# A change to a kernel

A Trainium2 kernel in raw Bass. Each change is traced through the code before it is run; then its result is given, and at the end why.

## The inputs

From the reference program:

~~~python
D_MODEL = 1024
BATCH = 1
SEQ = 1024
DEPTH = 1
CHUNK = 64
Q_BLOCK = 128
SGU_CHUNK = 128
HEAD_DIM = 64
D_ATTN = D_MODEL // 2
N_ATTN_HEADS = D_ATTN // HEAD_DIM
D_SGU = D_MODEL // 2
SGU_GROUP_DIM = 64
N_SGU_GROUPS = D_SGU // SGU_GROUP_DIM
D_MIX = D_ATTN + D_SGU
D_IN = 3 * D_ATTN + N_ATTN_HEADS + 2 * D_SGU
D_FF = -(-8 * D_MODEL // (3 * 256)) * 256
EPS = 1e-6
CTX_LEN = 256
GRID_W = 64
N_HEADS = 16
N_KV_HEADS = 4
GROUP = N_HEADS // N_KV_HEADS
HEAD_DIM_2 = D_MODEL // N_HEADS
ATTN_WIDTH = N_HEADS * HEAD_DIM_2
KV_WIDTH = N_KV_HEADS * HEAD_DIM_2
WINDOW = 128
ROPE_BASE = 10000.0
CONV_WIDTH = D_MODEL
CONV_SIZE = 3
N_EXPERTS = 16
EXPERT_FF = D_MODEL
CAPACITY_FACTOR = 2
N_MOD = 6
IN_WIDTH = ATTN_WIDTH + 2 * KV_WIDTH + 3 * CONV_WIDTH + 2 * D_MODEL
NEG_INF = -1e30
_drawn_inputs = setup_inputs
def setup_inputs(seed=0):
    out = dict(first_inputs(seed))
    for name, value in second_inputs(seed + 1).items():
        if name != "x":
            out[name + "_2"] = value
    return out
def setup_inputs(seed=0):
    import zlib
    import numpy as np
    out = dict(_drawn_inputs(seed))
    spreads = {}
    factors = {'sgu_ln_g': 4.874,
     'sgu_ln_b': 8.0,
     'ctx_2': 20.699,
     'b_mod_2': 3.038,
     'norm1_g_2': 7.39,
     'attn_sink_2': 8.0,
     'norm2_g_2': 51.621,
     'final_norm_g_2': 7.518,
     'c_ctx_2': 5.181,
     'w_proj_attn_2': 3.121}
    for name, (base, spread) in spreads.items():
        noise = np.random.default_rng([zlib.crc32(name.encode()), seed]).standard_normal(out[name].shape)
        drawn = base * np.exp(spread * noise) if base else spread * noise
        out[name] = jnp.asarray(drawn.astype(out[name].dtype))
    for name, factor in factors.items():
        out[name] = (out[name] * factor).astype(out[name].dtype)
    return out
~~~

## The kernel

This version passes the check below. Parts that the changes do not touch are left out, as marked.

~~~python
from contextlib import ExitStack
import numpy as np
import concourse.bass as bass
from concourse import mybir
F32 = mybir.dt.float32
F32R = mybir.dt.float32r
U32 = mybir.dt.uint32
ALU = mybir.AluOpType
ACT = mybir.ActivationFunctionType
AX = mybir.AxisListType
KB = 256
EPS = 1e-6
NEG = -1.0e30
NT = 8
# ... lines 15 to 49 left out
class Marks:
    def __init__(self, new_sem):
        self.new_sem, self.sems, self.count, self.value = new_sem, {}, {}, {}
    def sem(self, name):
        name = SEM_OF.get(name, name)
        if name not in self.sems:
            self.sems[name] = self.new_sem("s_" + name.strip("~"))
# ... lines 57 to 62 left out
    def then_inc(self, sem, by):
        return self
class Engine:
    def __init__(self, name, e, marks):
        self.name, self.e, self.marks, self.seen = name, e, marks, {}
        self.turn, self.freed, self.kept = 0, [None] * 8, ()
    def did(self, name, *key):
        return self._counted(name, key, 1)
    def landed(self, name, *key):
        return self._counted(name, key, 16)
    def named(self, name, *key):
        self.marks.value[(name, *key)] = self.marks.counted(name)
# ... lines 75 to 79 left out
    def wait_ge(self, name, *key):
        m = self.marks
        if self.e is None:
            return
        value = m.value[(name, *key)] if key or name[-1] != "~" else m.counted(name)
        sem = m.sem(name)
        if self.seen.get(sem.name, 0) < value:
            self.e.wait_ge(sem, value)
            self.seen[sem.name] = value
# ... lines 89 to 95 left out
    def take(self, b, *freed_by):
        if self.freed[b]:
            self.wait_ge(*self.freed[b])
        self.freed[b] = freed_by
    def matmul(self, o, l, r, first, last, **k):
        return Unsent() if self.e is None else self.e.matmul(o, l, r, start=first, stop=last, **k)
    def transpose(self, o, i, ident):
        return Unsent() if self.e is None else self.e.transpose(o, i, ident)
    def activation(self, o, i, fn, **k):
        return Unsent() if self.e is None else self.e.activation(o, i, fn, **k)
    def tensor_tensor(self, o, a, b, op):
        return Unsent() if self.e is None else self.e.tensor_tensor(o, a, b, op)
# ... lines 108 to 110 left out
        return Unsent() if self.e is None else self.e.scalar_tensor_tensor(out=o, in0=a, scalar=s, in1=b, op0=op0, op1=op1)
    def tensor_tensor_reduce(self, **k):
        return Unsent() if self.e is None else self.e.tensor_tensor_reduce(**k)
# ... lines 114 to 131 left out
    def max(self, o, i):
        return Unsent() if self.e is None else self.e.max(o, i)
# ... lines 134 to 140 left out
        return Unsent() if self.e is None else self.e.dma_start(o, i, accum_op=ALU.add)
# ... lines 142 to 151 left out
def wrows(w, c0, n, k0=0, nk=8):
    return w[k0 * 128:(k0 + nk) * 128, c0:c0 + n].rearrange("(k p) n -> p k n", p=128)
def tile128(i):
    return slice(i * 128, (i + 1) * 128)
# ... lines 156 to 163 left out
):
    ctx = ExitStack()
    with ctx:
        def sb(name, shape, dt=F32):
# ... lines 168 to 170 left out
        x1_dram, x2_dram, xh_dram, xa_dram, y_dram, sa_dram, sc_dram = (
            nc.dram_tensor(f"{n}_scratch", [1024, 1024], F32, kind="Internal").ap()
# ... lines 173 to 188 left out
        ident = sb("ident", [128, 128])[:]
# ... lines 190 to 192 left out
        PS = ctx.enter_context(nc.psum_tensor("PS", [128, 8, 512], F32))
# ... lines 194 to 200 left out
        def ar(kb, *dims):
            return shaped(piece(AR0 + kb, int(np.prod(dims)), F32), dims)
# ... lines 203 to 212 left out
        def feat(w, c0, n=256, gain=None):
            WT.append(([(whole, wrows(w, c0, n))], 8, n, gain))
        def rows4(w, c0, k0, nk=4, gain=None):
# ... lines 216 to 226 left out
        for c0 in (128, 256, 384):
# ... lines 228 to 230 left out
        for c0 in (2056, 1544):
# ... lines 232 to 234 left out
        for c0 in (0, 512):
# ... lines 236 to 278 left out
        def w_split(n):
            _, nk, cols_, _ = WT[n]
            kb = 16 + 16 * (n % 2) if n < W_O2 + 2 else AR0 + 88 + 16 * (n - W_O2 - 2)
            s, lo = piece(kb, 4096, F32R), 2048 if nk * cols_ > 1024 else 1024
# ... lines 283 to 289 left out
        def w_high(act, n, k0=0, k1=8):
# ... lines 291 to 297 left out
            elif n >= 2:
                act.wait_ge(*w_done.get(n - 2, ("w_low", 0)))
# ... lines 300 to 306 left out
        def w_low(dve, n, k0=0, k1=8):
# ... lines 308 to 324 left out
        bank_of = {}
        def feat_group(pe, n, mt, h, rhs, sem, key, freed_by, ready=None):
            H, L = w_split(n)
            b = pe.bank(*freed_by)
            bank_of[(sem, *key)] = b
# ... lines 330 to 338 left out
        def tok_group(pe, n, i, k0, nk, K, lhs, sem, key, freed_by, wk0=0):
# ... lines 340 to 347 left out
        def ps(sem, *key):
            return PS[:, bank_of.get((sem, *key), 0), :]
        def turn4(pe, src, k0, m, sem, key, freed_by):
            b = pe.bank(*freed_by)
            bank_of[(sem, *key)] = b
# ... lines 353 to 399 left out
        def setup_pool(pool):
            pool.memset(ident, 0.0).then_inc(*pool.did("pool_order~"))
            pool.wait_ge("pool_order~")
            pool.affine_select(out=ident, in_=ident, compare_op=ALU.not_equal, fill=1.0, base=0,
                               pattern=[[-1, 128]], channel_multiplier=1).then_inc(*pool.did("masks", "ident"))
# ... lines 405 to 498 left out
        def setup_pe(pe):
            pe.wait_ge("masks", "ident")
# ... lines 501 to 504 left out
            pe.transpose(PS[:, 7, 128:136], bs[0:8, :], ident[0:8, 0:8]).then_inc(*pe.did("vec_turned"))
# ... lines 506 to 615 left out
        nms, rsum = sm(2, 16), sm(2, 16)
# ... lines 617 to 627 left out
        def scores(b):
            return PS[:, b:b + 2, :].rearrange("p a n -> p (a n)")
# ... lines 630 to 635 left out
        def qk1(pe, s):
# ... lines 637 to 643 left out
            for c0 in range(0, n, 512):
                wd = min(512, n - c0)
                for a in range(2):
                    hp = slice(64 * a, 64 * a + 64)
                    t = pe.matmul(PS[:, score_banks1(s, a)[c0 // 512], 0:wd], q[hp, tile128(i)], k[hp, c0:c0 + wd], True, True,
                                  skip_group_check=True)
# ... lines 650 to 1136 left out
        def mod_add(dve, q):
            c = q // 4
            dve.wait_ge(f"mod_raw{q % 2}", q)
            for k in range(2):
                for j in mod_rows(c):
                    s_ = cc[:, j, 2 * (q % 4) + k:2 * (q % 4) + k + 1]
                    if q % 4 + k == 0:
# ... lines 1144 to 1146 left out
                        dve.tensor_scalar(acc_of(c, j), mraw[q % 2][:, k, :], s_, None, ALU.mult).then_inc(*dve.did("mod_step", c, j))
                    else:
                        dve.wait_ge("mod_step", c, j)
                        dve.scalar_tensor_tensor(acc_of(c, j), mraw[q % 2][:, k, :], s_, acc_of(c, j), ALU.mult, ALU.add).then_inc(
# ... lines 1151 to 1241 left out
        def gu_high(act, c, P):
# ... lines 1243 to 1246 left out
            if P in ("P6", "P7", "P5", "P3"):
                act.wait_ge("gu_sum", c, {"P6": "S2", "P7": "S3", "P5": "S1", "P3": "S4"}[P])
            if m < 8:
                act.wait_ge(*w_done.get(W_O + 2 + m // 4, ("w_low", 0)))
# ... lines 1251 to 1261 left out
        def gu_sums(pool, c):
# ... lines 1263 to 1267 left out
            for S, P, a, b, op in (("S1", "P5", a21, a22, ALU.add), ("S2", "P6", S_of["S1"], a11, ALU.subtract),
# ... lines 1269 to 1273 left out
                if S == "S4":
                    pool.wait_ge("gu_sum", c, "S2")
# ... lines 1276 to 1357 left out
        hs = [tuple(rr(32 + 4 * j + a, 512) for a in (0, 2)) for j in range(4)]
# ... lines 1359 to 1391 left out
        def h_ring_load(sp, j):
# ... lines 1393 to 1397 left out
            sp.dma_start(h_slot[s_], h_block(b, t, 1)).then_inc(*sp.landed(f"h_in{s_}", "d", j))
        def w_ring_load(sp, j):
# ... lines 1400 to 1405 left out
            sp.dma_start(w_slot[s_], w_block(b, t, 1)).then_inc(*sp.landed(f"wd_in{s_}", "d", j))
# ... lines 1407 to 1410 left out
        ASIDE = [("S1", 0), ("S1", 1), ("S1", 2), ("S3", 0), ("S2", 0), ("S2", 1), ("S2", 2), ("T3", 0),
                 ("S3", 1), ("T3", 1), ("S3", 2), ("T3", 2)]
        SUM_AT = {("T1", 0): 4, ("T1", 1): 5, ("T1", 2): 11, ("S1", 0): 13, ("S1", 1): 17, ("S1", 2): 21, ("S3", 0): 25,
                  ("S2", 0): 28, ("S2", 1): 31, ("S2", 2): 34, ("T3", 0): 38, ("S3", 1): 42, ("T3", 1): 43,
                  ("S3", 2): 46, ("T3", 2): 47}
        places_aside = [dU3, shaped(piece(8, 2048, F32), (4, 512))]
        def aside_load(sp, S, c):
# ... lines 1418 to 1422 left out
            src = w_block("B12", t0, m) if S == "T3" else h_block({"S1": "A22", "S2": "A11", "S3": "A21"}[S], t0, m)
# ... lines 1424 to 1453 left out
        def down_sp(sp):
            sp.wait_ge("gu_acc", 21, "P7")
            for c, (t0, m) in enumerate(CHUNKS):
# ... lines 1457 to 1492 left out
        def ffn_pe(pe):
            gu_product(pe, 0, "P1")
            gu_product(pe, 1, "P1")
            pe.kept = early = (bank_of["gu_acc", 1, "P1"],)
# ... lines 1497 to 1501 left out
            pe.kept += (bank_of["gu_acc", 0, "P5"],)
# ... lines 1503 to 1505 left out
            pe.kept += (bank_of["gu_acc", 0, "P7"],)
# ... lines 1507 to 1521 left out
        def down_pe(pe):
            for P in DN_ORDER:
                added = P in ("P2", "P3")
                for t in range(11):
                    n = dn_step(P, t)
                    (ah, al), (bh, bl) = hs[n % 4], ws[n % 4]
                    pe.wait_ge("h_low", n, "B")
                    for i in range(4):
                        b = dn_bank(P, i)
                        if t == 0:
                            pe.take(b, *(("dn_s1", i) if P == "P1" else ("x2_half", DN_TAKEN[P], i)))
                        mm3(pe, PS[:, b, :], (ah[:, tile128(i)], al[:, tile128(i)]), (bh, bl), t == 0 and not added, t == 10,
                            **(dict(skip_group_check=True) if added else {})).then_inc(*pe.did("dn_acc", n, i))
                    if P == "P3" and 2 <= t < 6:
                        _, a, k0 = md_parts[t - 2]
                        pe.wait_ge("cx_shifted", a)
                        pe.turn = t - 2
                        turn4(pe, cx[:, a, :], k0, 4, "md_turned", ("c", a, k0), ("md_low", md_no["c", a, k0]))
            pe.turn = 0
# ... lines 1541 to 1574 left out
        def dn_source(n, x):
            P, t = DN_ORDER[n // 11], n % 11
            if x == "A":
                if P in ("P5", "P6", "P3"):
                    return s_all[:, t, :], added({"P5": "S1", "P6": "S2", "P3": "S4"}[P], t)
# ... lines 1580 to 1591 left out
        def dn_highs(act, n):
            for x, ring in (("A", hs), ("B", ws)):
# ... lines 1594 to 1603 left out
        def dn_lows(dve, n):
            for x, ring in (("A", hs), ("B", ws)):
# ... lines 1606 to 1616 left out
        def dn_sum(dve, S, c):
# ... lines 1618 to 1621 left out
            if S == "T1":
                v, ready = ring_rows(W_AT, "P1", w_ring, "wd_in", c)
                out_, a, b, op = tv, v, tv, ALU.subtract
                ready.append((CT_IN[c],))
            elif S == "S1":
                out_, a, b, op, ready = sv, sv, aside, ALU.add, []
            elif S == "S2":
# ... lines 1629 to 1741 left out
        def h2_mean(dve, h):
            s4 = slice(4 * h, 4 * h + 4)
# ... lines 1744 to 1845 left out
        def ffn_pool(pool):
# ... lines 1847 to 1861 left out
            for i in range(4, NT):
# ... lines 1863 to 1878 left out
        def down_pool(pool):
# ... lines 1880 to 1905 left out
            for i in range(4, NT):
# ... lines 1907 to 1910 left out
        kc, vc, v2, k2 = ar(128, 2, 256), ar(130, 2, 256), ar(132, 8, 256), ar(144, 2, 1024)
        cosT, sinT = ar(68, 1024), ar(72, 1024)
        SB = {"S1": ar(64, 4, 128), "S2": ar(66, 4, 128), "S3": ar(124, 4, 128), "S4": ar(126, 4, 128)}
# ... lines 1914 to 1920 left out
        md_no = {(*t, k0): 2 * n + k0 // 4 for n, t in enumerate(md_tiles) for k0 in (0, 4)}
# ... lines 1922 to 2004 left out
        def kc_pe(pe, mt):
            H, L = w_split(W_K2)
            b = pe.bank("kc_out_v" if mt else "kc_out_a")
            bank_of["kc_acc", mt] = b
# ... lines 2009 to 2014 left out
        def v2_pe(pe, n):
            H, L = w_split(W_V2)
            b = pe.bank(*v2_out(n))
            bank_of["v2_acc", n] = b
# ... lines 2019 to 2041 left out
        ST_SUM = {"P6": "S2", "P7": "S3", "P5": "S1", "P3": "S4"}
# ... lines 2043 to 2065 left out
        def st_sums(e, c):
            if c == NST or e.name != ("DVE" if c else "POOL"):
# ... lines 2068 to 2073 left out
            for S, P, a, b, op in (("S1", "P5", a21, a22, ALU.add), ("S2", "P6", SB["S1"], a11, ALU.subtract),
                                   ("S3", "P7", a11, a21, ALU.subtract), ("S4", "P3", a12, SB["S2"], ALU.subtract)):
                if c:
                    e.wait_ge("w_low", W_ST + c - 1, P)
                if S == "S2":
                    e.wait_ge(st_sum(c), c, "S1")
                if S == "S4":
                    e.wait_ge(st_sum(c), c, "S2")
                e.tensor_tensor(SB[S], a, b, op).then_inc(*e.did(st_sum(c), c, S))
        def st_high(act, c, P):
# ... lines 2084 to 2090 left out
            else:
                act.wait_ge(*w_done.get(W_K2 if ST_PLACE[P] >= 32 else W_V2, ("w_low", 0)))
# ... lines 2093 to 2107 left out
        def st_product(pe, c, P):
            H, L = st_split(P)
            Bh, Bl = XB[ST_B[P]]
            if P == "P2":
                bank_of["st_acc", c, P] = bank_of["st_acc", c, "P1"]
                pe.wait_ge("st_s1", c)
            elif P == "P3":
                bank_of["st_acc", c, P] = bank_of["st_acc", c, "P5"]
                pe.wait_ge("st_up", c, "22")
            else:
                bank_of["st_acc", c, P] = pe.bank(*{"P1": ("st_c11", c), "P6": ("st_up", c, "U2"), "P7": ("st_up", c, "U3"),
# ... lines 2119 to 2121 left out
            for k in range(4):
                t = mm3(pe, ps("st_acc", c, P), (H[:, k, :], L[:, k, :]), (Bh[:, k, :], Bl[:, k, :]),
                        k == 0 and P not in ("P2", "P3"), k == 3, **(dict(skip_group_check=True) if P in ("P2", "P3") else {}))
# ... lines 2125 to 2228 left out
        def conv_taps(dve, m, step):
            y = yb[m % 2]
            w0, w1, w2_ = (vecT[:, V_CW + 8 * s_ + m:V_CW + 8 * s_ + m + 1] for s_ in range(3))
# ... lines 2232 to 2279 left out
        def second_sp(sp):
            w_load(sp, W_ST)
            w_load(sp, W_ST + 1)
            for i in range(NT):
# ... lines 2284 to 2293 left out
            sp.dma_start(k2, q_dram[1024:1280, :].rearrange("(k p) n -> p k n", p=128)).then_inc(*sp.landed("k_in"))
# ... lines 2295 to 2305 left out
            for i in range(4, NT):
                q_load(sp, i)
        def second_pe(pe):
# ... lines 2309 to 2330 left out
            pe.kept = (bank_of["st_acc", 0, "P1"], bank_of["st_acc", 0, "P5"])
# ... lines 2332 to 2335 left out
            pe.kept = (bank_of["st_acc", 0, "P5"], bank_of["st_acc", 0, "P7"])
# ... lines 2337 to 2345 left out
            pe.turn = 0
        def second_act(act):
# ... lines 2348 to 2351 left out
            act.activation(kc[:, 0, :], ps("kc_acc", 0)[:, 0:256], ACT.Copy).then_inc(*act.did("kc_out_a"))
# ... lines 2353 to 2394 left out
            for c in range(1, NST):
# ... lines 2396 to 2410 left out
                if c == LAST:
                    for k in range(4):
                        y_high(act, 0, k)
# ... lines 2414 to 2417 left out
        def second_dve(dve):
# ... lines 2419 to 2430 left out
            dve.tensor_copy(kc[:, 1, :], ps("kc_acc", 1)[:, 0:256]).then_inc(*dve.did("kc_out_v"))
# ... lines 2432 to 2476 left out
            for c in range(1, NST):
# ... lines 2478 to 2512 left out
                if c == LAST:
                    y_low(dve, 0, 0)
                    y_low(dve, 0, 1)
                st_c12(dve, c)
        def second_pool(pool):
            pool.dma_start(sinkr, attn_sink_2[0].rearrange("a b -> (a b)").partition_broadcast(128)).then_inc(*pool.landed("sink_in"))
# ... lines 2519 to 2530 left out
            for c in range(NST):
# ... lines 2532 to 2542 left out
                if kind == "g":
                    gate_store(pool, j, *((0, 0) if c == 0 else (1, 1)))
                    gate_store(pool, j, *((1, 1) if c == 0 else (0, 0)))
                    if c == LAST:
                        mix_masks(pool)
                    gate_store(pool, j, 1, 0)
# ... lines 2549 to 2555 stand in the diff
        q2t = ar(0, 8, 8, 128)
        yl_raw = [ar(76, 8, 512), ar(92, 8, 512)]
        yl_of = [rr(76, 8, 512), rr(92, 8, 512)]
        yh_at = [64, 66, 124, 126, 108, 110, 112, 114, 116, 118, 120, 122, 68, 70, 72, 74]
        yh = [rr(kb, 512) for kb in yh_at]
        gs = [ar(57, 512), ar(59, 512)]
        pcb = [ar(140, 512), ar(142, 512)]
        NS2 = 64
        NFILL = 64
        def q2_of(i):
            return q2t[:, (i + 4) % 8]
        def q_load(sp, i):
            sp.dma_start(q2_of(i), q_dram[0:1024, tile128(i)].rearrange("(k p) n -> p k n", p=128)).then_inc(*sp.landed(f"q_in{i}"))
# ... lines 2569 to 2574 left out
        def y_high(act, h, k):
            act.wait_ge(f"y_back{h}")
            n = 8 * h + k
            if n < 4:
                act.wait_ge("w_low", W_ST + LAST)
            elif n < 12:
                act.wait_ge("st_acc", LAST, "P3")
            else:
                for x in range(4):
                    act.wait_ge(f"g_st{x}", 7)
            act.activation(yh_of(h, k), yl_raw[h][:, k, :], ACT.Copy).then_inc(*act.did("y_high", h, k))
        def y_low_of(h):
            return "y_low_p" if h else "y_low"
        def y_low(e, h, k):
            e.wait_ge("y_high", h, k)
            e.tensor_tensor(yl_of[h][:, k, :], yl_raw[h][:, k, :], yh_of(h, k).bitcast(F32), ALU.subtract).then_inc(
                *e.did(y_low_of(h), h, k))
        def y_parts(s):
            return [(n // 8, n % 8) for n in (2 * s + 4, 2 * s + 5)] if s < 6 else []
        def step2(s):
            i, pr, j = s // 8, s // 4 % 2, s % 4
            return i, pr, j, (8 * pr + j, 8 * pr + 4 + j)
        def keys2(i):
            return ["c0", "c1"] + list(range(max(0, i - 1), min(NT, i + 2)))
# ... lines 2599 to 2607 stand in the diff
            if n >= 2:
                sp.wait_ge("pc_out", n - 2)
            else:
                sp.wait_ge("st_acc", LAST, "P2")
                for x in range(4):
                    sp.wait_ge(f"g_st{x}", 7)
            sp.dma_start(gs[n % 2], sc_dram[tile128(n // 2), half512(n % 2)]).then_inc(*sp.landed(f"gl{n % 2}", "c", n))
        def mix_sp(sp):
            gs_load(sp, 0)
            gs_load(sp, 1)
            for j in range(8):
                gs_load(sp, 2 * j + 2)
# ... lines 2620 to 2651 stand in the diff
                for c in chunks2(s):
                    pe.wait_ge(*p2_out(s, c))
            pe.take(7, "o2_taken", g)
            ks = keys2(i)
            for n, j in enumerate(ks):
                for a in range(2):
                    vs = slice((2 * pr + a) * 64, (2 * pr + a + 1) * 64)
                    val = vc[:, int(j[1]), vs] if isinstance(j, str) else v2[:, j, vs]
                    rows = PT2[a][:, n, :] if n < 4 else PT5[:, a, :]
# ... lines 2661 to 2668 stand in the diff
            for j in range(4):
                t = pe.transpose(PS[:, b, tile128(j)], rspread[:, j, :], ident)
            t.then_inc(*pe.did("o2_sums", g))
        def fill_part(pe, p, k1):
            n, k = p // 4, 2 * (p % 4) + k1
            w, h = W_PC + n // 2, n % 2
            H, L = w_split(w)
            if k == 0:
                pe.take(6, "pc_out", n)
            pe.wait_ge("w_low", w)
            pe.wait_ge(y_low_of(h), h, k)
            t = mm3(pe, PS[:, 6, :], (H[:, k, :], L[:, k, :]), (yh_of(h, k), yl_of[h][:, k, :]), k == 0, k == 7)
            if k == 7:
                t.then_inc(*pe.did("pc_acc", n))
                w_done[w] = ("pc_acc", n)
        def mix_pe(pe):
            pe.wait_ge("k_in")
            pe.wait_ge(*v2_out(4))
            pe.wait_ge(*v2_out(5))
# ... lines 2688 to 2723 stand in the diff
                e.tensor_copy(p2_place(s, c), p).then_inc(*e.did("p2_out_v", s, c))
        def exp2(act, s, a):
            if s >= NS2:
                return
# ... lines 2728 to 2734 stand in the diff
            hs = slice(8 * (g % 2), 8 * (g % 2) + 8)
            act.wait_ge("sink_arg", g)
            act.activation(esk[:, hs], esk[:, hs], ACT.Exp).then_inc(*act.did("sink_exp", g))
        def o2_take(act, g):
            act.wait_ge("o2_acc", g)
            if g >= 2:
# ... lines 2741 to 2766 stand in the diff
            o2_take(act, 15)
        def max2(dve, s):
            i, pr, j, heads = step2(s)
# ... lines 2770 to 2785 stand in the diff
            dve.reciprocal(rinv[:, hs], rinv[:, hs]).then_inc(*dve.did("o2_rinv", g))
        def o2_normed(dve, g):
            dve.wait_ge("o2_taken", g)
            dve.wait_ge("o2_sums", g)
            dve.tensor_tensor(q2_of(g // 2)[:, 4 * (g % 2):4 * (g % 2) + 4, :], on[g % 2].rearrange("p (k n) -> p k n", n=128),
                              ps("o2_sums", g).rearrange("p (k n) -> p k n", n=128), ALU.mult).then_inc(*dve.did("o2_out", g))
        def pc_take(dve, n):
            dve.wait_ge("pc_acc", n)
            dve.wait_ge(f"gl{n % 2}", "c", n)
            if n >= 2:
                dve.wait_ge(f"pc_st{n % 2}", n - 2)
            dve.tensor_tensor(pcb[n % 2], PS[:, 6, :], gs[n % 2], ALU.mult).then_inc(*dve.did("pc_out", n))
        def mix_dve(dve):
            dve.wait_ge("amask")
            dve.wait_ge("sink_in")
            dve.tensor_scalar(nsink, sinkr, -1.0, None, ALU.mult).then_inc(*dve.did("dve_order~"))
            dve.wait_ge("dve_order~")
# ... lines 2803 to 2824 stand in the diff
            pool.memset(amask0, 0.0).then_inc(*pool.did("pool_order~"))
            pool.wait_ge("pool_order~")
            pool.affine_select(out=amask[:, 256:384], in_=amask[:, 256:384], compare_op=ALU.is_ge, fill=NEG, base=0,
                               pattern=[[1, 128]], channel_multiplier=-1).then_inc(*pool.did("amask", 0))
            pool.affine_select(out=amask[:, 512:640], in_=amask[:, 512:640], compare_op=ALU.is_ge, fill=NEG, base=0,
                               pattern=[[-1, 128]], channel_multiplier=1).then_inc(*pool.did("amask", 1))
            pool.affine_select(out=amask0[:, 384:512], in_=amask0[:, 384:512], compare_op=ALU.is_ge, fill=NEG, base=0,
                               pattern=[[-1, 128]], channel_multiplier=1).then_inc(*pool.did("amask", 2))
        def mix_pool(pool):
            for s in range(NS2):
                for h, k in y_parts(s):
                    if h:
                        y_low(pool, h, k)
                if s % 4 == 3:
                    g = s // 4
                    hs = slice(8 * (g % 2), 8 * (g % 2) + 8)
# ... lines 2841 to 2843 left out
                    pool.tensor_copy(rspread.rearrange("p j (a d) -> p j a d", d=64),
                                     rinv[:, hs].rearrange("p (a j) -> p j a", j=4).unsqueeze(3).to_broadcast(
# ... lines 2846 to 2905 left out
                    *act.did("m2_high", n))
        def proj_dve(dve):
            for h in range(2):
                if h:
                    w_low(dve, W_PA + 1)
# ... lines 2911 to 2917 stand in the diff
                        dve.wait_ge("pc_st0")
                        dve.wait_ge("pc_st1")
                    dve.wait_ge("o2_high", h, k)
                    dve.tensor_tensor(by_tile(ol[:, k, half512(h)]), o2_raw(k, h), by_tile(oh[:, k, half512(h)]).bitcast(F32),
                                      ALU.subtract).then_inc(*dve.did("o2_low", h, k))
# ... lines 2923 to 2939 left out
        def proj_pool(pool):
# ... lines 2941 to 2946 left out
            for a, c in enumerate((4, 3)):
                pool.dma_start(a2raw[0:8, a, :], rows_dram[0, 1024 * c:1024 * c + 1024].rearrange("(k p) -> k p", p=128)).then_inc(
                    *pool.landed("grows_in"))
            for i in range(NT):
# ... lines 2951 to 2964 left out
        ROUTE = [("out", 0, 0, 0, 4), ("out", 1, 0, 0, 4), ("out", 2, 0, 0, 4), ("out", 0, 0, 4, 8), ("out", 1, 0, 4, 8),
                 ("out", 2, 0, 4, 8), ("shift",), ("out", 0, 1, 0, 8), ("norm", 0),
                 ("out", 1, 1, 0, 8), ("turn", 0, 0), ("turn", 0, 4), ("norm", 1),
                 ("out", 2, 1, 0, 8), ("route", 0, 0, 8), ("turn", 1, 0), ("turn", 1, 4), ("norm", 2), ("choose", 0),
                 ("out", 3, 0, 0, 8), ("route", 1, 0, 8), ("turn", 2, 0), ("turn", 2, 4), ("choose", 1),
                 ("out", 3, 1, 0, 8), ("route", 2, 0, 8), ("norm", 3), ("choose", 2),
                 ("out", 4, 0, 0, 8), ("turn", 3, 0), ("turn", 3, 4),
                 ("out", 4, 1, 0, 8), ("route", 3, 0, 8), ("norm", 4), ("choose", 3),
                 ("out", 5, 0, 0, 8), ("turn", 4, 0), ("turn", 4, 4),
                 ("out", 5, 1, 0, 8), ("route", 4, 0, 8), ("norm", 5), ("choose", 4),
                 ("out", 6, 0, 0, 8), ("turn", 5, 0), ("turn", 5, 4), ("pair", 0),
                 ("out", 6, 1, 0, 8), ("route", 5, 0, 8), ("norm", 6), ("choose", 5),
                 ("out", 7, 0, 0, 8), ("turn", 6, 0), ("turn", 6, 4), ("pair", 1),
                 ("out", 7, 1, 0, 4), ("route", 6, 0, 8), ("turn", 7, 0), ("choose", 6), ("out", 7, 1, 4, 8),
                 ("pair", 2), ("route", 7, 0, 4), ("turn", 7, 4), ("norm", 7), ("route", 7, 4, 8), ("choose", 7), ("pair", 3)]
# ... lines 2980 to 2995 left out
        def out2_sp(sp):
            for n in range(W_O2 + 1, W_END):
                w_load(sp, n)
            for i in range(NT):
                x2_tile_load(sp, i)
        def out2_part(pe, i, c, k0, k1):
            if k0 == 0:
                bank_of["o2p_acc", i, c] = pe.bank("x3_gated", i, c)
            for k in range(k0, k1):
# ... lines 3005 to 3009 left out
            if k1 == 8:
                t.then_inc(*pe.did("o2p_acc", i, c))
        def out2_pe(pe):
            pe.turn = 0
            b = pe.bank("a2_cols")
            bank_of["a2_turned",] = b
            pe.wait_ge("grows_in")
            for a in range(2):
                t = pe.transpose(PS[:, b, 8 * a:8 * a + 8], a2raw[0:8, a, :], ident[0:8, 0:8])
            t.then_inc(*pe.did("a2_turned"))
            for what, *part in ROUTE:
# ... lines 3021 to 3023 left out
                elif what == "shift":
                    b = pe.bank("lc_out")
                    bank_of["lc_acc",] = b
# ... lines 3027 to 3031 left out
                elif what == "turn":
# ... lines 3033 to 3035 left out
                elif what == "route":
                    k0, k1 = part
                    if k0 == 0:
                        bank_of["lg_acc", i] = pe.bank("lg_raw", i)
                    pe.wait_ge("wr_gain")
                    pe.wait_ge(*x3T_out(i, 0))
                    if k1 == 8:
                        pe.wait_ge(*x3T_out(i, 4))
                    for k in range(k0, k1):
                        t = pe.matmul(ps("lg_acc", i)[:, 0:16], x3T[i % 2][:, k, :], wr2[:, k, :], k == 0, k == 7)
                    if k1 == 8:
                        t.then_inc(*pe.did("lg_acc", i))
                elif what == "pair":
                    if i == 0:
                        b = pe.bank("top", 0)
                        bank_of["aff_turned",] = b
                        pe.kept = (b,)
                    pe.wait_ge("softmax", i + 4)
                    pe.transpose(PS[0:32, bank_of["aff_turned",], tile128(i)], aff2[:, i, :], ident).then_inc(*pe.did("aff_turned", i))
        def out2_act(act):
# ... lines 3056 to 3058 left out
            for what, *part in ROUTE:
# ... lines 3060 to 3070 left out
                elif what == "turn" and part[0] == 4:
# ... lines 3072 to 3084 left out
        def out2_dve(dve):
# ... lines 3086 to 3096 left out
            for what, *part in ROUTE:
# ... lines 3098 to 3126 left out
                elif what == "turn" and part[0] == 0:
# ... lines 3128 to 3145 left out
        def out2_pool(pool):
# ... lines 3147 to 3152 left out
            for i in range(NT):
# ... lines 3154 to 3167 left out
        for e_ in range(16):
# ... lines 3169 to 3173 left out
            for what, j in steps:
                if what in ("turn_x", "turn_h"):
                    moe_order.append((what, j, None))
                elif j >= 0:
                    moe_order.append((what, j, len(EW)))
# ... lines 3179 to 3190 left out
        def e_load(sp, n):
# ... lines 3192 to 3197 left out
            elif n == 8:
                for s_ in range(3):
                    sp.wait_ge(f"xh_st{s_}")
                sp.wait_ge("x3_turned", 7, 4)
            elif n == 10:
                sp.wait_ge("x3_scaled")
                for s_ in range(4):
                    sp.wait_ge(f"xa_st{s_}")
# ... lines 3206 to 3231 left out
        def keep_busy(pe, n):
            b = pe.bank()
            for _ in range(n):
                pe.matmul(PS[:, b, 0:128], ident, ident, True, True)
        def router_pe(pe):
# ... lines 3237 to 3239 left out
            bank_of["top_turned",] = b
            pe.wait_ge("top_idf")
            pe.transpose(PS[:, b, 0:32], vals[0:32], ident[0:32, 0:32])
            pe.transpose(PS[:, b, 32:64], idf[0:32], ident[0:32, 0:32]).then_inc(*pe.did("top_turned"))
            b = pe.bank("idx_out")
            bank_of["top_reversed",] = b
# ... lines 3246 to 3304 left out
        def expert_product(pe, n, lhs, what, e, freed_by):
            banks = [pe.bank(freed_by, e, c) for c in range(2)]
            for c in range(2):
                bank_of["e_acc", what, e, c] = banks[c]
            order = {("up", 14): UP_14, ("up", 15): UP_15, ("down", 15): DOWN_15}.get((what, e), BY_TILE)
# ... lines 3310 to 3342 left out
        def e_freed(n):
            return w_freed.get(n, ("e_acc", n))
# ... lines 3345 to 3431 left out
        def moe_dve(dve):
            turn_x_dve(dve, 0)
            for what, e, n in moe_order:
# ... lines 3435 to 3474 left out
                elif what == "down" and e < 15:
                    dve.wait_ge("grows_in")
                    for s_ in range(4):
                        dve.wait_ge(f"xa_st{s_}")
# ... lines 3479 to 3500 left out
        def moe_pool(pool):
            for s_ in range(4):
                pool.wait_ge(f"xa_st{s_}")
            for s_ in range(3):
                pool.wait_ge(f"xh_st{s_}")
# ... lines 3506 to 3526 left out
        def final_sp(sp):
# ... lines 3528 to 3532 left out
            for i in range(NT):
                sp.wait_ge("e_low", 181 + i // 2)
                sp.dma_start(XF[i], xa_dram[tile128(i), :]).then_inc(*sp.landed(f"x_in{i}", "f"))
            for i in range(NT):
# ... lines 3537 to 3674 left out
        for name, run in (("PE", run_pe), ("ACT", run_act), ("DVE", run_dve), ("POOL", run_pool), ("SP", run_sp)):
# ... lines 3676 to 3688 left out
        def _(eng):
            run_dve(Engine("DVE", eng, marks))
# ... lines 3691 to 3702 left out
    row = (n // 64).astype(np.float32)[:, None] * inv[None, :]
# ... lines 3704 to 3708 left out
def kernel(**inputs):
# ... lines 3710 to 3716 left out
    for name in _INS + ["cos", "sin"]:
        a = _np.ascontiguousarray(cos if name == "cos" else sin if name == "sin" else inputs[name])
        arrays[f"in_{name}_dram"] = a
        args.append(nc.dram_tensor(f"in_{name}_dram", a.shape, _mybir.dt.from_np(a.dtype), kind="ExternalInput").ap())
    for i, (shape, dtype) in enumerate(_OUTS):
        dt = _mybir.dt.from_np(_np.dtype(dtype))
        args.append(nc.dram_tensor(f"out_{i}_dram", shape, dt, kind="ExternalOutput").ap())
# ... lines 3724 to 3727 left out
~~~

## The check

Each version is built for the chip and then run in the instruction-level simulator with its race detector on. The run must end, and the outputs must be finite and agree with the reference within bounds. A version can fail by a data race, a semaphore race, a deadlock, NaN or inf, wrong values, a read of memory that it has not written, or a refusal by the build. The simulator fills memory that was never written with NaN and refuses most reads of bytes that still belong to an earlier tile.

## Change 1, to the kernel above

~~~diff
--- before.py
+++ after.py
@@ -2549,7 +2549,7 @@
                     gate_store(pool, j, 0, 1)
         amask, amask0, rspread = ar(48, 640), ar(50.5, 512), ar(52.5, 4, 128)
         sinkr, esk, nsink = sm(16), sm(16), sm(16)
-        S2 = [[ar(32 + 5 * i + 2.5 * a, 640) for a in range(2)] for i in range(3)]
+        S2 = [[ar(32 + 5 * i + 2.5 * a, 640) for a in range(2)] for i in range(3)] + [[ar(54.5, 640), ar(61, 640)]]
         PT2 = [piece(24 + 16 * a, 2048, F32).rearrange("p (k n) -> p k n", n=512) for a in range(2)]
         PT5 = piece(4, 1024, F32).rearrange("p (a n) -> p a n", n=512)
         on = sil
@@ -2599,9 +2599,11 @@
         def chunks2(s):
             return [0, 1] + ([2] if len(keys2(s // 8)) == 5 else [])
         def p2_out(s, c):
-            return ("p2_out_v" if c == 1 or (c == 2 and s % 2) else "p2_out_a", s, c)
+            if c == 2:
+                return ("p2_out_v" if s // 2 % 2 else "p2_out_a", s | 1, 2)
+            return ("p2_out_v" if c else "p2_out_a", s, c)
         def p2_place(s, c):
-            return PT2[c][:, :, tile128(s % 4)] if c < 2 else PT5[:, :, tile128(s % 4)]
+            return PT2[c][:, :, tile128(s % 4)] if c < 2 else PT5[:, :, 128 * (s % 4) - 128:128 * (s % 4) + 128]
         def gs_load(sp, n):
             if n >= 16:
                 return
@@ -2620,32 +2622,46 @@
                 if j < 7:
                     w_load(sp, W_PC + j + 2)
                 gs_load(sp, 2 * j + 3)
+        QK_PIECES = ((0, 1, 384, 640), (1, 0, 256, 640), (0, 0, 0, 256), (1, 1, 256, 640), (0, 0, 256, 512), (0, 0, 512, 640),
+                     (1, 0, 0, 256), (0, 1, 0, 256), (1, 1, 0, 128), (0, 1, 256, 384), (1, 1, 128, 256))
+        def scores2(s, a, lo, hi):
+            o = 640 * (2 * a + s % 2)
+            return PS[:, 0:5, :].rearrange("p b n -> p (b n)")[:, o + lo:o + hi]
         def qk2(pe, s):
             i, pr, j, heads = step2(s)
             pe.wait_ge(f"q_in{i}")
-            for a in range(2):
-                pe.take(2 * a, "s2_max", s, a)
-                pe.take(2 * a + 1, "s2_max", s, a)
-            k0, k1 = max(0, i - 1), min(NT, i + 2)
-            pieces_ = [(0, 256, kc[:, pr, :]), (256, 256, k2[:, pr, k0 * 128:(k0 + 2) * 128])]
-            if k1 - k0 == 3:
-                pieces_.append((512, 128, k2[:, pr, tile128(k1 - 1)]))
-            for c0, wd, keys in pieces_:
-                for a in range(2):
+            for b in range(5):
+                pe.take(b, "s2_max", s + 1, 1)
+            k0, n = max(0, i - 1), 128 * len(keys2(i))
+            for x, (a, b, lo, hi) in enumerate(QK_PIECES):
+                hi = min(hi, n)
+                if lo < hi:
                     hp = slice(64 * a, 64 * a + 64)
-                    t = pe.matmul(PS[:, 2 * a + c0 // 512, c0 % 512:c0 % 512 + wd], q2_of(i)[hp, 4 * pr + j, :], keys[hp, :],
-                                  True, True, skip_group_check=True)
-            t.then_inc(*pe.did("s2_acc", s))
+                    keys = kc[hp, pr, lo:hi] if hi <= 256 else k2[hp, pr, k0 * 128 + lo - 256:k0 * 128 + hi - 256]
+                    if x == 6:
+                        pe.wait_ge("s2_begun", s)
+                    t = pe.matmul(scores2(s + b, a, lo, hi), q2_of(i)[hp, 4 * pr + j + b, :], keys, True, True, skip_group_check=True)
+                    if x == 0:
+                        t.then_inc(*pe.did("s2_begun", s))
+            t.then_inc(*pe.did("s2_acc", s // 2))
+        def turn_bank(pe):
+            pe.turn += 1
+            return 5 if pe.turn % 2 else 7
         def turn2(pe, s, c):
-            b = 4 + pe.turn % 2
-            pe.turn += 1
+            b = turn_bank(pe)
             pe.take(b, *p2_out(s, c))
             bank_of["p2_turned", s, c] = b
-            for n, (a, k) in enumerate([(c, k) for k in range(4)] if c < 2 else [(0, 4), (1, 4)]):
-                pe.wait_ge("s2_exp", s, a)
-                t = pe.transpose(PS[:, b, tile128(n)], S2[s % 3][a][:, tile128(k)], ident)
+            for k in range(4):
+                pe.wait_ge("s2_exp", s, c)
+                t = pe.transpose(PS[:, b, tile128(k)], S2[s % 4][c][:, tile128(k)], ident)
             t.then_inc(*pe.did("p2_turned", s, c))
-            pe.named("p2_turned", s)
+        def turn_fifth(pe, s):
+            b = turn_bank(pe)
+            pe.take(b, *p2_out(s, 2))
+            bank_of["p2_turned", s + 1, 2] = b
+            for n, (a, s_) in enumerate(((0, s), (0, s + 1), (1, s), (1, s + 1))):
+                t = pe.transpose(PS[:, b, tile128(n)], S2[s_ % 4][a][:, tile128(4)], ident)
+            t.then_inc(*pe.did("p2_turned", s + 1, 2))
         def values2(pe, g):
             i, pr = g // 2, g % 2
             for s in range(4 * g, 4 * g + 4):
@@ -2661,8 +2677,7 @@
                     t = pe.matmul(PS[64 * a:64 * a + 64, 7, :], val, rows, n == 0, n == len(ks) - 1, skip_group_check=True)
             t.then_inc(*pe.did("o2_acc", g))
         def sums2(pe, g):
-            b = 4 + pe.turn % 2
-            pe.turn += 1
+            b = turn_bank(pe)
             pe.take(b, "o2_out", g)
             bank_of["o2_sums", g] = b
             pe.wait_ge("o2_spread", g)
@@ -2688,36 +2703,38 @@
             pe.wait_ge("kc_out_a")
             pe.wait_ge("kc_out_v")
             qk2(pe, 0)
-            for s in range(NS2):
-                j = s % 4
-                if s == 0:
-                    for k1 in range(2):
-                        fill_part(pe, 0, k1)
-                if s + 1 < NS2:
-                    qk2(pe, s + 1)
-                if s and j == 0:
+            for s in range(2):
+                for k1 in range(2):
+                    fill_part(pe, s, k1)
+            for s in range(0, NS2, 2):
+                if s + 2 < NS2:
+                    qk2(pe, s + 2)
+                if s and s % 4 == 0:
                     values2(pe, s // 4 - 1)
-                turn2(pe, s, 0)
-                turn2(pe, s, 1)
-                if s:
-                    for k1 in range(2):
-                        fill_part(pe, s, k1)
+                pe.turn = 0
+                for s_ in (s, s + 1):
+                    for c in range(2):
+                        turn2(pe, s_, c)
+                        if s:
+                            fill_part(pe, s_, c)
                 if len(chunks2(s)) == 3:
-                    turn2(pe, s, 2)
-                if s > 4 and j == 1:
+                    turn_fifth(pe, s)
+                pe.named("p2_turned", s)
+                pe.named("p2_turned", s + 1)
+                if s and s % 4 == 0:
                     sums2(pe, s // 4 - 1)
             values2(pe, 15)
             sums2(pe, 15)
             pe.turn = 0
         def p2_evacuate(e, s, c):
-            if c not in chunks2(s) or p2_out(s, c)[0] != {"ACT": "p2_out_a", "DVE": "p2_out_v"}[e.name]:
+            if c not in chunks2(s) or p2_out(s, c)[1] != s or p2_out(s, c)[0] != {"ACT": "p2_out_a", "DVE": "p2_out_v"}[e.name]:
                 return
             e.wait_ge("p2_turned", s, c)
             if s == 0 and c == 1:
                 e.wait_ge("y_st0", 6)
             if s >= 4:
                 e.wait_ge("o2_acc", s // 4 - 1)
-            p = PS[:, bank_of.get(("p2_turned", s, c), 4), 0:512 if c < 2 else 256].rearrange("p (k n) -> p k n", n=128)
+            p = PS[:, bank_of.get(("p2_turned", s, c), 5), :].rearrange("p (k n) -> p k n", n=128 if c < 2 else 256)
             if e.name == "ACT":
                 e.activation(p2_place(s, c), p, ACT.Copy).then_inc(*e.did("p2_out_a", s, c))
             else:
@@ -2728,7 +2745,7 @@
             i, pr, j, heads = step2(s)
             h = heads[a]
             act.wait_ge("s2_max", s, a)
-            v = S2[s % 3][a][:, 0:128 * len(keys2(i))]
+            v = S2[s % 4][a][:, 0:128 * len(keys2(i))]
             act.activation(v, v, ACT.Exp, bias=nms[:, i % 2, h:h + 1], scale=-1.0, accum_out=rsum[:, i % 2, h:h + 1]).then_inc(
                 *act.did("s2_exp", s, a))
         def sink_exp(act, g):
@@ -2741,26 +2758,30 @@
                 act.wait_ge("o2_out", g - 2)
             act.activation(on[g % 2], PS[:, 7, :], ACT.Copy).then_inc(*act.did("o2_taken", g))
         def mix_act(act):
-            exp2(act, 0, 0)
-            exp2(act, 0, 1)
-            for s in range(NS2):
+            for s in range(2):
+                exp2(act, s, 0)
+                exp2(act, s, 1)
+            for s in range(0, NS2, 2):
                 if s >= 12 and s % 8 == 4:
                     w_high(act, W_PC + s // 8 + 1)
-                if s % 4 == 0 and s:
-                    sink_exp(act, s // 4 - 1)
-                if s == 0:
-                    exp2(act, 1, 0)
-                    exp2(act, 1, 1)
+                if s % 4 == 2:
+                    sink_exp(act, s // 4)
+                late = s and s % 4 == 0
+                if late:
+                    exp2(act, s + 2, 0)
+                    exp2(act, s + 2, 1)
+                    o2_take(act, s // 4 - 1)
                 p2_evacuate(act, s, 0)
-                if s:
-                    exp2(act, s + 1, 0)
-                    exp2(act, s + 1, 1)
-                p2_evacuate(act, s, 2)
-                if s > 4 and s % 4 == 1:
-                    o2_take(act, s // 4 - 1)
-                for h, k in y_parts(s):
-                    y_high(act, h, k)
-            sink_exp(act, 15)
+                if not late:
+                    exp2(act, s + 2, 0)
+                    exp2(act, s + 2, 1)
+                p2_evacuate(act, s + 1, 0)
+                exp2(act, s + 3, 0)
+                exp2(act, s + 3, 1)
+                p2_evacuate(act, s + 1, 2)
+                for s_ in (s, s + 1):
+                    for h, k in y_parts(s_):
+                        y_high(act, h, k)
             act.wait_ge("pc_acc", 15)
             for k in range(4):
                 o2_round(act, 0, k)
@@ -2770,16 +2791,19 @@
             n = 128 * len(keys2(i))
             for a in range(2):
                 h = heads[a]
-                dve.wait_ge("s2_acc", s)
-                if s >= 3:
-                    dve.wait_ge("p2_turned", s - 3)
-                dve.tensor_tensor_reduce(out=S2[s % 3][a][:, 0:n], in0=scores(2 * a)[:, 0:n], in1=(amask if i else amask0)[:, 0:n],
+                dve.wait_ge("s2_acc", s // 2)
+                if s >= 4:
+                    dve.wait_ge("p2_turned", s - 4)
+                dve.tensor_tensor_reduce(out=S2[s % 4][a][:, 0:n], in0=scores2(s, a, 0, n), in1=(amask if i else amask0)[:, 0:n],
                                          scale=-0.125, scalar=nsink[:, h:h + 1], op0=ALU.add, op1=ALU.min,
                                          accum_out=nms[:, i % 2, h:h + 1]).then_inc(*dve.did("s2_max", s, a))
+        def sink_arg(dve, g):
+            i, hs = g // 2, slice(8 * (g % 2), 8 * (g % 2) + 8)
+            dve.wait_ge("s2_max", 4 * g + 3, 1)
+            dve.tensor_tensor(esk[:, hs], sinkr[:, hs], nms[:, i % 2, hs], ALU.add).then_inc(*dve.did("sink_arg", g))
         def row_sums2(dve, g):
             i, hs = g // 2, slice(8 * (g % 2), 8 * (g % 2) + 8)
             dve.wait_ge("s2_exp", 4 * g + 3, 1)
-            dve.tensor_tensor(esk[:, hs], sinkr[:, hs], nms[:, i % 2, hs], ALU.add).then_inc(*dve.did("sink_arg", g))
             dve.wait_ge("sink_exp", g)
             dve.tensor_tensor(rinv[:, hs], esk[:, hs], rsum[:, i % 2, hs], ALU.add).then_inc(*dve.did("dve_order~"))
             dve.wait_ge("dve_order~")
@@ -2803,22 +2827,31 @@
             max2(dve, 0)
             y_low(dve, 0, 2)
             y_low(dve, 0, 3)
-            for s in range(NS2):
+            max2(dve, 1)
+            for s in range(0, NS2, 2):
+                g, late = s // 4, s and s % 4 == 0
                 if s >= 12 and s % 8 == 4:
                     w_low(dve, W_PC + s // 8 + 1)
-                if s + 1 < NS2:
-                    max2(dve, s + 1)
+                if s % 4 == 2:
+                    if g:
+                        o2_normed(dve, g - 1)
+                    sink_arg(dve, g)
+                if s + 2 < NS2:
+                    max2(dve, s + 2)
+                    if late:
+                        max2(dve, s + 3)
                 p2_evacuate(dve, s, 1)
-                p2_evacuate(dve, s, 2)
-                for h, k in y_parts(s):
-                    if h == 0:
-                        y_low(dve, h, k)
-                if s % 4 == 3:
-                    row_sums2(dve, s // 4)
-                if s > 4 and s % 4 == 1:
-                    o2_normed(dve, s // 4 - 1)
-                if s % 4 == 3:
-                    pc_take(dve, s // 4)
+                if s + 2 < NS2 and not late:
+                    max2(dve, s + 3)
+                p2_evacuate(dve, s + 1, 1)
+                p2_evacuate(dve, s + 1, 2)
+                for s_ in (s, s + 1):
+                    for h, k in y_parts(s_):
+                        if h == 0:
+                            y_low(dve, h, k)
+                if s % 4 == 2:
+                    row_sums2(dve, g)
+                    pc_take(dve, g)
         def mix_masks(pool):
             pool.wait_ge("st_acc", LAST, "P2")
             pool.memset(amask, 0.0).then_inc(*pool.did("pool_order~"))
@@ -2911,7 +2944,7 @@
                 for k in range(8):
                     if h == 0 and k == 2:
                         dve.wait_ge("o2_acc", 15)
-                        dve.wait_ge("s2_acc", 63)
+                        dve.wait_ge("s2_acc", 31)
                     if h == 0 and k == 4:
                         o2_normed(dve, 15)
                     if h == 0 and k == 5:
~~~

### Trace

1. Hunks in order.
- `S2` gains a fourth pair at `ar(54.5, 640)` and `ar(61, 640)`; indices become `s % 4`.
- `p2_out(s, 2)` is keyed `s | 1`; `p2_place` for c=2 spans 256 columns of `PT5`.
- `QK_PIECES`, `scores2`, `qk2`: two steps of scores in banks 0 to 4; new semaphore `s2_begun`; `s2_acc` keyed `s // 2`.
- `turn_bank` gives 5 or 7; `turn2`, the new `turn_fifth` and `sums2` use it.
- `mix_pe` steps by 2, with `pe.turn = 0` on each trip.
- `p2_evacuate` filters on the key and uses wider views.
- `exp2`, `max2` use the ring of 4; `mix_act`, `mix_dve` are reordered; `sink_arg` is split off.
- `proj_dve` waits on `"s2_acc", 31`.

2. SBUF. 640 fp32 is 2.5 KiB. `rspread` covers 52.5 to 54.5, the new `S2[3][0]` 54.5 to 57, `gs` 57 to 61, `S2[3][1]` 61 to 63.5, and `yh` starts at 64. No printed buffer overlaps. The first write is `max2(dve, 3)`, behind `s2_acc` 1 and `amask`. Earlier users of these bytes are in lines left out.

3. Score layout. The offsets are (a0,b0)=0, (a0,b1)=640, (a1,b0)=1280, (a1,b1)=1920, ending at 2560, which is five banks. The pieces in order:
- x0: 1024 to 1280, bank 2
- x1: 1536 to 1920, bank 3
- x2: 0 to 256, bank 0
- x3: 2176 to 2560, bank 4
- x4: 256 to 512, bank 0
- x5: 512 to 640, bank 1
- x6: 1280 to 1536, bank 2
- x7: 640 to 896, bank 1
- x8: 1920 to 2048, bank 3
- x9: 896 to 1024, bank 1
- x10: 2048 to 2176, bank 4

No output crosses a bank, and each (a,b) is covered from 0 to 640. With n=512 (i=0, 7), x5 is skipped and the others are clipped. `keys` picks `kc` exactly when hi ≤ 256. Every matmul has start set, which clears bits, not data.

4. Do two row tiles write one bank together? The Trainium skill, PSUM, states that different row tiles must not write one bank at once and that software must order them. Banks 0 and 1 hold only a=0, banks 3 and 4 only a=1. Bank 2 has x0 (a=0) and x6 (a=1), and `if x == 6: pe.wait_ge("s2_begun", s)` waits on the increment attached to x0. x0 has lo=384 < 512, so it always exists. The last `t` is x10, which carries only `s2_acc`.

5. PE writes against `max2` reads. `qk2(s)` records `("s2_max", s + 1, 1)` for banks 0 to 4, the last of the four reads, and `qk2(s + 2)` waits on it. `max2(s)` waits on `s2_acc` `s // 2`, which ends at 62 // 2 = 31 and matches `proj_dve`. A read of `scores2` starts at 640·k and crosses banks; the old `scores` view crossed banks too, and the Trainium skill, Advanced Engine Details and Errata, states that trn2 reads several banks in one instruction. Bank 4, formerly a turn bank, has its previous owner in `freed[4]`, waited on by the first `take`.

6. Bank 7 sequence. Trip s=4 on PE:
- `values2(0)` takes 7 and records `o2_taken` 0.
- turn(4,0) takes 5; turn(4,1) takes 7 and waits on `o2_taken` 0.
- (5,0) takes 5; (5,1) takes 7.
- i=0 has four keys, so `sums2(0)` gets 5 and records `o2_out` 0.

Trip s=8 has five keys: `turn_fifth` gets 5, `sums2(1)` gets 7 and records `o2_out` 1. Trip s=10: (10,1) on 7 waits on `o2_out` 1. Every use passes through `take`.

7. Deadlock, late trip s=8. ACT runs `exp2(10)`, `o2_take(1)`, evacuate(8,0). `exp2(10)` needs `max2(10)`, which needs `qk2(10)` and `p2_turned` 6, both issued before the blocked turn(8,1). DVE runs `max2(10)`, `max2(11)` (needs `p2_turned` 7, from trip 6), then evacuate(8,1). `values2(1)` needs `p2_out` of steps 4 to 7, from earlier trips. turn(9,0) waits on ACT's evacuate(8,0), which follows `o2_take(1)`; no cycle. `sums2(1)` waits on `o2_spread` 1, fed by `row_sums2(1)` in DVE trip 6, which needs `exp2(7,1)` from ACT trip 4 and `sink_exp(1)` from ACT trip 6.

8. Deadlock, trip s=10. DVE starts with `o2_normed(1)`, needing `o2_sums` 1 from the end of PE trip 8. PE trip 10 issues `qk2(12)`, needing `s2_max` 11 from DVE trip 8, then turns waiting on `o2_out` 1; that resolves. ACT `sink_exp(2)` needs `sink_arg(2)`, behind `o2_normed(1)` and `s2_max` 11. PE trip 8 needs from ACT only trip 8 work and `exp2(8)`, `exp2(9)` from trip 6. In trip 10, `max2(13)` follows evacuate(10,1) and needs `p2_turned` 9; `exp2(13)` follows evacuate(11,0). No wait points forward to its own dependant.

9. Fills. `fill_part(s_, c)` waits on `y_low(h, k)`. Parts 0 and 1 need k=0 to 3: `y_low` 2 and 3 come after `max2(0)`, which needs only `qk2(0)`. Trip 2 fills parts 2 and 3, k=4 to 7, from `y_parts(0)` and `y_parts(1)` of trip 0. Trip 4 needs (1,0) to (1,3), n=8 to 11, from trip 2; trip 6 needs n=12 to 15, from trip 4. `pe.take(6, "pc_out", n)` at trip 4n waits on `pc_take(n-1)` from trip 4n−2, whose `pc_acc` came in that PE trip. `W_PC + 2` is first used at p=16; its `w_high` is at s=12, waiting in unprinted lines. If that wait is `w_done[W_PC]`, it is `pc_acc` 1 from trip 6.

10. Fifth chunk. At s=10, `p2_out(10, 2)` is `p2_out_v`, key 11; `p2_evacuate(dve, 11, 2)` gives 11 // 2 % 2 = 1, the same name. At s=8 it is ACT, key 9. The transposes are ordered (a0,s),(a0,s+1),(a1,s),(a1,s+1), viewed [2,256], into `PT5` columns 0:256 for s=9 and 256:512 for s=11. `s2_exp` was waited on in the preceding turns. `values2` waits on key `s | 1`.

11. `S2` ring. `max2(s)` waits on the named `p2_turned` s−4, named after `turn_fifth`, so all reads of that slot are complete. Writes to `PT2` wait on `o2_acc` `s // 4 - 1`.

12. Small buffers.
- `esk[hs]`: `sink_arg(g)` overwrites what `row_sums2(g-2)` read, ordered by `dve_order~`; ACT's earlier write was waited on as `sink_exp`.
- `nms`: `max2` for tile i+2 against `exp2` reads of tile i is ordered through `p2_turned` s−4, whose turns waited on later `s2_exp`. Against the `sink_arg` read on DVE itself, the `sink_exp` wait in `row_sums2` covers it.
- `rsum`: `exp2` for group g+4 against the `row_sums2(g)` read is ordered by `s2_max`, issued after `dve_order~`.
- `rinv`: `row_sums2(g+2)` follows `o2_normed(g)`, which waited on `o2_sums`, behind Pool's `o2_spread`.
- `on[g % 2]` is guarded by `o2_out` g−2.

13. Tail. At s=62, DVE runs `o2_normed(14)`, `sink_arg(15)`, `row_sums2(15)`; ACT runs `sink_exp(15)`. `values2(15)` takes 7; `sums2(15)` with turn 4 gets bank 5. `o2_normed(15)` stays in `proj_dve`, and `ps("o2_sums", g)` follows `bank_of`. Bank 7 now also serves `o2_sums` for five-key groups; `o2_normed` waits on `o2_taken` and `o2_sums`, and bank 7 has one reader per take.

14. Weighing. No certain fault was found. The riskiest new access is the second row tile's write into bank 2, closed by `pe.wait_ge("s2_begun", s)`; next is the shared bank 7, closed by `pe.take`. Residual risk lies in unprinted earlier users of 54.5 to 57 and 61 to 63.5 KiB, and in the extra semaphore. The forecast is a pass.

Verdict before the run: it passes the check (chance of passing: 77 in 100).

### Result

The version passed the check. It also gave the right result on a Trainium2 chip.

## Why change 1 passed

A near version failed with a data race:

~~~text
PsumBankConflict: PSUM bank conflict (core 0): DVE READ(PS) and the earlier PE WRITE(PS) both use PSUM bank 3, partitions 0-31, and nothing orders them: the earlier instruction is PE instruction #7682 and engine DVE is only synchronized with PE instructions through #7680.
Prior Instruction I-20584 :  PE Matmult out=[dt.float32@PS_set+1920:[[4096, 128], [1, 128]]] in=[dt.float32@m16_65_set+32768:[[512, 64], [1, 128]], dt.float32@m75_124_set+528512:[[8192, 64], [1, 128]]] start_tensor_calc=True stop_tensor_calc=True tile_size=(64, 128) tile_position=(64, 0) 
[cut]
~~~

From that version to this one:

~~~diff
--- before.py
+++ after.py
@@ -2644,7 +2644,5 @@
                     if x == 0:
                         t.then_inc(*pe.did("s2_begun", s))
-                    if x == 6:
-                        t.then_inc(*pe.did("s2_acc", s))
-            t.then_inc(*pe.did("s2_acc", s + 1))
+            t.then_inc(*pe.did("s2_acc", s // 2))
         def turn_bank(pe):
             pe.turn += 1
@@ -2794,5 +2792,5 @@
             for a in range(2):
                 h = heads[a]
-                dve.wait_ge("s2_acc", s)
+                dve.wait_ge("s2_acc", s // 2)
                 if s >= 4:
                     dve.wait_ge("p2_turned", s - 4)
@@ -2947,5 +2945,5 @@
                     if h == 0 and k == 2:
                         dve.wait_ge("o2_acc", 15)
-                        dve.wait_ge("s2_acc", 63)
+                        dve.wait_ge("s2_acc", 31)
                     if h == 0 and k == 4:
                         o2_normed(dve, 15)
~~~

The weak place is the DVE read of scores while PE still writes the partner step. Banks 1 and 3 each hold columns of both steps: bank 3 has step s, a=1, up to column 1920, and step s+1 from 1920 to 2048.

The near version raised `"s2_acc", s` at `x == 6`, and `max2` waited on `dve.wait_ge("s2_acc", s)`. Pieces 7 to 10 came after that increment. The message names a 128-column write at `PS_set+1920` with `tile_position=(64, 0)`, which is piece 8, `(1, 1, 0, 128)`. PE #7682 stands two past #7680, which fits pieces 8 and 6. The reader is likely `max2(dve, 0)` with a=1, columns 1280 to 1792; its a=0 read, 0 to 512, stays in bank 0 and misses piece 7.

The bytes are disjoint. The rule comes from the Trainium skill, PSUM: two engines on one bank and quadrant collide even at different columns, and the message agrees.

This version has one increment, `t.then_inc(*pe.did("s2_acc", s // 2))`, on piece 10, and both steps wait on `"s2_acc", s // 2`. The same page states that matmuls complete in program order, so every piece has landed before either step's read.

The trace in hindsight. Steps 4 and 5 decided it: piece 10 carries `s2_acc` and `max2` waits on it, though neither step noted that banks 1 and 3 mix both steps.

Step 8, "only trip 8 work and `exp2(8)`, `exp2(9)`", is false: `values2(1)` also needs `p2_out_a` of steps 4 to 7, from ACT trips 4 and 6.

Step 13, "for five-key groups", is false: the tile of trip 4g+4 decides, so four-key group 1 gets bank 7 and five-key group 13 gets bank 5.

Steps 2, 5, 9 and 12 rested partly on left-out lines, step 9 on a guess about `w_done`. Its "waiting in unprinted lines" is not exact: `w_high` prints `act.wait_ge(*w_done.get(n - 2, ("w_low", 0)))` under `elif n >= 2:`. The run found no race on the new `S2` bytes, and the extra semaphore built.

To carry over. When a change packs the outputs of two steps into shared PSUM banks, list by bank, not by column, which matmuls follow the increment that a reader waits on; none of them may write a bank and quadrant that the reader touches unless it first waits for that read, as `qk2(s + 2)` does through `pe.take`.
